# A change to a kernel

A Trainium2 kernel in raw Bass. Each change is traced through the code before it is run; then its result is given, and at the end why.

## The inputs

From the reference program:

~~~python
D_MODEL = 1024
BATCH = 1
SEQ = 256
DEPTH = 1
DEC_BATCH = 8
DEC_SEQ = 1
PAST_LEN = 1024
PAGE_SIZE = 128
SSD_EXPAND = 2
D_INNER = SSD_EXPAND * D_MODEL
SSD_HEAD_DIM = 64
SSD_HEADS = D_INNER // SSD_HEAD_DIM
SSD_GROUPS = 8
SSD_HEADS_PER_GROUP = SSD_HEADS // SSD_GROUPS
D_STATE = 128
CONV_W = 4
CONV_DIM = D_INNER + 2 * SSD_GROUPS * D_STATE
SSD_CHUNK = 128
ATT_HEADS = 16
ATT_HEAD_DIM = 64
ATT_WIDTH = ATT_HEADS * ATT_HEAD_DIM
KV_HEADS = 4
KV_REP = ATT_HEADS // KV_HEADS
IDX_HEADS = 8
IDX_DIM = 64
TOPK_KEYS_MAX = 256
Q_BLOCK = 128
NUM_BUCKETS = 32
MAX_DISTANCE = 128
PEER_HEADS = 8
PEER_N_KEYS = 128
PEER_EXPERTS = PEER_N_KEYS * PEER_N_KEYS
PEER_KEY_DIM = 256
PEER_HALF = PEER_KEY_DIM // 2
PEER_TOPK = 16
PEER_BLOCK = 128
EPS = 1e-6
IN_SPLITS = (D_INNER, CONV_DIM, SSD_HEADS,
             ATT_WIDTH, KV_HEADS * ATT_HEAD_DIM, KV_HEADS * ATT_HEAD_DIM,
             IDX_HEADS * IDX_DIM, IDX_DIM, IDX_HEADS,
             D_MODEL, D_MODEL)
~~~

The reference program's inputs, by name, type and shape:

~~~text
x_prompt: float32 [1, 256, 1024]
x_sample: float32 [8, 1, 1024]
cache_k: float32 [1, 80, 128, 4, 64]
cache_v: float32 [1, 80, 128, 4, 64]
cache_idx_k: float32 [1, 80, 128, 64]
state_ssm: float32 [1, 8, 32, 64, 128]
state_conv: float32 [1, 8, 3, 4096]
page_table: int32 [8, 8]
rel_bias: float32 [32, 16]
norm1_g: float32 [1, 1024]
w_in: float32 [1, 1024, 10344]
conv_w: float32 [1, 4, 4096]
conv_b: float32 [1, 4096]
dt_bias: float32 [1, 32]
a_log: float32 [1, 32]
d_skip: float32 [1, 32]
ssd_norm_g: float32 [1, 2048]
q_norm_g: float32 [1, 64]
k_norm_g: float32 [1, 64]
w_branch_a: float32 [1, 2048, 1024]
w_branch_b: float32 [1, 1024, 1024]
w_out: float32 [1, 1024, 1024]
norm2_g: float32 [1, 1024]
peer_wq: float32 [1, 1024, 2048]
peer_keys: float32 [1, 2, 8, 128, 128]
peer_u: float32 [1, 16384, 1024]
peer_v: float32 [1, 16384, 1024]
~~~

## The kernel

This version passes the check below. Parts that the changes do not touch are left out, as marked.

~~~python
from contextlib import ExitStack
import concourse.bass as bass
from concourse import mybir
import numpy as np
ALU = mybir.AluOpType
ACT = mybir.ActivationFunctionType
AX = mybir.AxisListType
F32 = mybir.dt.float32
I32 = mybir.dt.int32
U32 = mybir.dt.uint32
P = 128
D_MODEL, D_INNER, CONV_DIM = 1024, 2048, 4096
KD = D_MODEL // P
# ... lines 14 to 21 left out
HEADS, KVH, REP, HD = 16, 4, 4, 64
IH = 8
SSDH, GROUPS, NST = 32, 8, 128
# ... lines 25 to 49 left out
def tensors(nc, ctx, **shapes):
    return [ctx.enter_context(nc.sbuf_tensor(n, [s[0], *s[1:]], F32)) for n, s in shapes.items()]
# ... lines 52 to 56 left out
def signals(nc, ctx, prefix=""):
# ... lines 58 to 66 left out
def norm_in(nc, k):
    with ExitStack() as ctx:
        sem = signals(nc, ctx)
        xsq, g1, rms = tensors(nc, ctx, n1_xsq=(P, KD, T), n1_g=(P, KD), n1_rms=(P, T))
        ps = ctx.enter_context(nc.psum_tensor("n1_ps", [P, 512], F32))
# ... lines 72 to 107 left out
class Projection:
    def __init__(self, nc, ctx, k):
# ... lines 110 to 114 left out
        self.ps = ctx.enter_context(nc.psum_tensor("pi_ps", [P, BANKS, 512], F32))
# ... lines 116 to 135 left out
    def evacuate(self, act, n):
# ... lines 137 to 140 left out
        elif n < GATE0:
# ... lines 142 to 145 left out
            act.activation(self.raw[:, s, 3:3 + TP], self.ps[:, n % BANKS, 0:TP], ACT.Copy)
            act.activation(self.blocks(s)[:, :, 3], self.ps[:, n % BANKS, TP:T], ACT.Copy
# ... lines 148 to 154 left out
    def convolve(self, dve, n):
# ... lines 156 to 166 left out
        dve.tensor_scalar(cv, self.raw[:, s, 0:CV], self.cw[:, i, 0:1], self.cb[:, i:i + 1], ALU.mult, ALU.add
                          ).then_inc(self.tap, 1)
        for j in range(1, CW):
            dve.wait_ge(self.tap, i * (CW - 1) + j)
            dve.scalar_tensor_tensor(out=cv, in0=self.raw[:, s, j:j + CV], scalar=self.cw[:, i, j:j + 1], in1=cv,
                                     op0=ALU.mult, op1=ALU.add
# ... lines 173 to 188 left out
class LastGates:
    SLOTS = 3
    def __init__(self, nc, ctx, k):
        self.k = k
        self.w, = tensors(nc, ctx, lg_w=(P, self.SLOTS, KD * P))
        self.ps = ctx.enter_context(nc.psum_tensor("lg_ps", [P, 512], F32))
# ... lines 195 to 224 left out
def project_attention(nc, k):
    with ExitStack() as ctx:
# ... lines 227 to 253 left out
        def _(act):
# ... lines 255 to 260 left out
            with act.Fori(0, N_ATT // WSLOTS) as i:
                for s in range(WSLOTS):
                    act.wait_ge(pj.multiplied, i * WSLOTS + s + 1)
                    act.activation(k.att[:, bass.ds(i * WSLOTS + s, 1), :], pj.ps[:, s % BANKS:s % BANKS + 1, 0:T],
                                   ACT.Copy).then_inc(pj.evacuated, 1)
            act.wait_ge(pj.multiplied, N_ATT + 1)
            act.activation(k.misc[:], pj.ps[:, N_ATT % BANKS, 0:T], ACT.Copy).then_inc(pj.evacuated, 1)
# ... lines 268 to 275 left out
def prepare_attention(nc, k, tiles):
    with ExitStack() as ctx:
# ... lines 278 to 280 left out
        ps = ctx.enter_context(nc.psum_tensor("pa_ps", [P, 2, 512], F32))
        tr = ctx.enter_context(nc.psum_tensor("pa_tr", [P, 3, 512], F32))
        pt = ctx.enter_context(nc.psum_tensor("pa_pt", [P, 512], F32))
# ... lines 284 to 311 left out
        def _(act):
            def square(n):
                if n >= 2:
                    act.wait_ge(summed, n - 1)
                act.activation(sq[:, n % 2], k.att[:, n, :], ACT.Square).then_inc(squared, 1)
            square(0)
            square(1)
            for n in range(NQ + NK):
# ... lines 320 to 327 left out
                if n + 2 < NQ + NK:
                    square(n + 2)
# ... lines 330 to 374 left out
def choose_prompt(nc, k, tiles):
    TAIL = 4
    with ExitStack() as ctx:
# ... lines 378 to 381 left out
        ps = ctx.enter_context(nc.psum_tensor("cp_ps", [P, 4, 512], F32))
        weighed, multiplied, rectified, added, cut, found, replaced, masked, final = (sem("cp_" + n) for n in (
            "w", "mm", "relu", "add", "cut", "max", "rep", "mask", "final"))
# ... lines 385 to 417 left out
        def _(dve):
            dve.tensor_scalar(iw[:], k.mnat[:, :, IW_P:IW_P + IH], IH ** -0.5, None, ALU.mult).then_inc(weighed, 1)
            dve.wait_ge(weighed, 1)
            for n, (i, h) in enumerate(steps):
# ... lines 422 to 426 left out
                else:
                    dve.wait_ge(added, n)
                    dve.scalar_tensor_tensor(out=s, in0=r[:, n % 4, 0:width(i)], scalar=iw[:, i, h:h + 1], in1=s,
                                             op0=ALU.mult, op1=ALU.add).then_inc(added, 1)
# ... lines 431 to 464 left out
def score_sample(nc, k):
    with ExitStack() as ctx:
# ... lines 467 to 470 left out
        tr = ctx.enter_context(nc.psum_tensor("cs_tr", [P, 2, 512], F32))
        small = ctx.enter_context(nc.psum_tensor("cs_small", [P, 512], F32))
        ps = ctx.enter_context(nc.psum_tensor("cs_ps", [P, 3, 512], F32))
# ... lines 474 to 512 left out
        def _(act):
            for b in range(TS):
# ... lines 515 to 517 left out
                act.activation(ikt[:, b % 2, :], tr[:, b % 2, :], ACT.Copy).then_inc(copied, 1)
# ... lines 519 to 539 left out
def attend_prompt(nc, k, tiles):
    NL, NPR, LAG_T, LAG_O = 3, 4, 2, 3
    with ExitStack() as ctx:
        sem = signals(nc, ctx)
        lg, pr, prt, st = tensors(nc, ctx, ap_l=(P, NL, TP), ap_p=(P, NPR, TP), ap_pt=(P, 2, TP), ap_st=(P, NPR, 4))
        psl = ctx.enter_context(nc.psum_tensor("ap_psl", [P, 2, 512], F32))
        pst = ctx.enter_context(nc.psum_tensor("ap_pst", [P, 2, 512], F32))
        pso = ctx.enter_context(nc.psum_tensor("ap_pso", [P, 2, 512], F32))
# ... lines 548 to 611 left out
        def _(dve):
            for m in range(N + 1):
                if m < N:
# ... lines 615 to 622 left out
                    dve.tensor_tensor_reduce(lg[:, m % NL, 0:w], psl[:, m % 2, 0:w], k.negp[:, i, 0:w], 1.0, LOW,
                                             ALU.add, ALU.max, s[:, 0:1]).then_inc(maxed, 1)
# ... lines 625 to 647 left out
        def _(act):
            for m in range(N + LAG_O):
# ... lines 650 to 657 left out
                if 0 <= n < N:
# ... lines 659 to 662 left out
                    act.activation(prt[:, n % 2, 0:w], pst[:, n % 2, 0:w], ACT.Copy).then_inc(copied, 1)
                n = m - LAG_O
                if n >= 0:
# ... lines 666 to 668 left out
                    act.activation(k.yatt[rows, 4 * j + r, i * P:(i + 1) * P], pso[rows, n % 2, 0:P], ACT.Copy
# ... lines 670 to 673 left out
def time_steps(nc, k, tiles):
    NP_, ALL = 2 * SSDH, 2 * SSDH + TS
    with ExitStack() as ctx:
        sem = signals(nc, ctx)
        bias, alog, x, a, e, u, l, seg, both = tensors(nc, ctx, **{"ts_" + n: (P, ALL) for n in "bias alog x a e u l".split()},
                                                       ts_seg=(P, NP_), ts_both=(P, 2 * TS))
        spread, = tensors(nc, ctx, ts_spread=(P, D_INNER))
        ps = ctx.enter_context(nc.psum_tensor("ts_ps", [P, 512], F32))
        px = ctx.enter_context(nc.psum_tensor("ts_px", [P, 512], F32))
# ... lines 683 to 692 left out
            for n in tiles:
                k.proj.load(sp, n + WSLOTS)
        @block.vector
        def _(dve):
            dve.memset(x[:], 0.0).then_inc(cleared, 1)
            dve.wait_ge(cleared, 1)
            dve.wait_ge(c_loaded, 64)
            dve.tensor_tensor(x[:, 0:NP_].rearrange("p (c h) -> p c h", c=2), k.mnat[:, :, DT_P:P],
                              bias[:, 0:NP_].rearrange("p (c h) -> p c h", c=2), ALU.add)
            dve.tensor_tensor(x[rows, NP_:ALL], k.misc[rows, TP:T], bias[rows, NP_:ALL], ALU.add).then_inc(step_v, 1)
            dve.wait_ge(step_a, 2)
            dve.tensor_scalar(u[:], e[:], 1.0, None, ALU.add).then_inc(step_v, 1)
            dve.wait_ge(step_v, 2)
            dve.scalar_tensor_tensor(out=a[:], in0=u[:], scalar=-1.0, in1=e[:], op0=ALU.add, op1=ALU.subtract
                                     ).then_inc(step_v, 1)
            dve.wait_ge(step_v, 3)
            dve.reciprocal(e[:], u[:]).then_inc(step_v, 1)
            dve.wait_ge(step_v, 4)
            dve.tensor_tensor(e[:], a[:], e[:], ALU.mult).then_inc(step_v, 1)
            dve.wait_ge(step_a, 3)
            dve.wait_ge(step_v, 5)
            dve.tensor_tensor(l[:], l[:], e[:], ALU.subtract).then_inc(step_v, 1)
            dve.wait_ge(step_v, 6)
            dve.scalar_tensor_tensor(out=k.dt[:], in0=x[:], scalar=0.0, in1=l[:], op0=ALU.max, op1=ALU.add
                                     ).then_inc(step_v, 1)
            dve.wait_ge(step_a, 4)
            dve.wait_ge(step_v, 7)
            dve.scalar_tensor_tensor(out=k.dA[:], in0=k.dt[:], scalar=-1.0, in1=alog[:], op0=ALU.mult, op1=ALU.mult
                                     ).then_inc(step_v, 1)
            dve.tensor_copy(both[rows, 0:TS], k.dt[rows, NP_:ALL]).then_inc(step_v, 1)
            dve.wait_ge(cumulated, 1)
            dve.tensor_scalar(k.nac[:], ps[:, 0:NP_], -1.0, None, ALU.mult).then_inc(step_v, 1)
            dve.wait_ge(step_v, 10)
            dve.tensor_tensor(seg[:], k.nac[:], ps[:, NP_:2 * NP_], ALU.add).then_inc(step_v, 1)
            dve.wait_ge(step_a, 6)
            dve.tensor_tensor(k.dec[:], seg[:], k.dt[:, 0:NP_], ALU.mult).then_inc(last, 1)
            dve.wait_ge(widened, 1)
            dve.tensor_copy(k.ex[:], px[:, 0:KI * 2 * TS].rearrange("p (c n) -> p c n", c=KI)).then_inc(last, 1)
            dve.wait_ge(last, 2)
        @block.scalar
        def _(act):
            act.wait_ge(step_v, 1)
            act.activation(a[:], x[:], ACT.Abs).then_inc(step_a, 1)
            act.wait_ge(step_a, 1)
            act.activation(e[:], a[:], ACT.Exp, scale=-1.0).then_inc(step_a, 1)
            act.wait_ge(step_v, 2)
            act.activation(l[:], u[:], ACT.Ln).then_inc(step_a, 1)
            act.wait_ge(c_loaded, 64)
            act.activation(alog[:], alog[:], ACT.Exp).then_inc(step_a, 1)
            act.wait_ge(step_v, 9)
            act.activation(both[rows, TS:2 * TS], k.dA[rows, NP_:ALL], ACT.Exp).then_inc(step_a, 1)
            act.wait_ge(step_v, 11)
            act.activation(seg[:], seg[:], ACT.Exp).then_inc(step_a, 1)
            act.activation(k.etot[:], ps[:, NP_:2 * NP_], ACT.Exp).then_inc(step_a, 1)
            for n in tiles:
                k.proj.evacuate(act, n)
            act.wait_ge(step_a, 7)
        @block.tensor
        def _(pe):
            for n in tiles:
                k.proj.multiply(pe, n)
            pe.wait_ge(step_v, 8)
            pe.matmul(ps[:, 0:NP_], k.tri, k.dA[:, 0:NP_], start=True, stop=True)
            pe.matmul(ps[:, NP_:2 * NP_], k.ones, k.dA[:, 0:NP_], start=True, stop=True).then_inc(cumulated, 1)
            pe.wait_ge(step_v, 9)
            pe.wait_ge(step_a, 5)
            for c in range(KI):
                mm = pe.matmul(px[:, c * 2 * TS:(c + 1) * 2 * TS], spread[rows, c * P:(c + 1) * P], both[rows, :],
                               start=True, stop=True, tile_position=(DT_P, 0))
            mm.then_inc(widened, 1)
def ssd_chunk(nc, k, c):
    t0 = c * P
    with ExitStack() as ctx:
        sem = signals(nc, ctx, f"sc{c}_")
        xdt, xdec, bnat, cb, lm, em, mx, ea, ce = tensors(
            nc, ctx, **{f"sc{c}_{n}": s for n, s in dict(
                xdt=(P, D_INNER), xdec=(P, D_INNER), bnat=(P, GROUPS, P), cb=(P, GROUPS, P), lm=(P, 2, 4, P),
                em=(P, 2, 4, P), mx=(P, 2, 4, P), ea=(P, 2, 4, P), ce=(P, 2, 4, P)).items()})
        if c:
            sq, = tensors(nc, ctx, sn_sq=(P, 2, 2, T))
# ... lines 773 to 779 stand in the diff
             "hsc", "hout"))
        squared, normsummed, sums_out, stored = (sem(n) for n in ("nsq", "nsum", "nout", "store"))
        block = ctx.enter_context(nc.Block())
        heads = lambda a, h0, n: a[:, c * SSDH + h0:c * SSDH + h0 + n]
        @block.tensor
        def _(pe):
            for n in range(6):
                if n >= 2:
                    pe.wait_ge(drained_v, n - 1)
                for i in range(4):
                    mm = pe.transpose(tr[:, n % 2, i * P:(i + 1) * P], k.xbc[:, 4 * n + i, t0:t0 + P], k.ident)
                mm.then_inc(turned, 1)
            for n in range(2):
                pe.wait_ge(drained_a, n + 1)
                for i in range(4):
                    g = 4 * n + i
                    mm = pe.matmul(tr[:, n, i * P:(i + 1) * P], k.xbc[:, KI + g, t0:t0 + P],
                                   k.xbc[:, KI + GROUPS + g, t0:t0 + P], start=True, stop=True)
                mm.then_inc(crossed, 1)
            def outputs(g):
                pe.wait_ge(mixed, g + 1)
                if c:
                    pe.wait_ge(carried, g + 1)
                if g >= 2:
                    pe.wait_ge(y_skip, g - 1)
                for r in range(4):
                    h = 4 * g + r
                    o = py[r % 2 * HD:r % 2 * HD + HD, g % 2, r // 2 * P:(r // 2 + 1) * P]
                    mm = pe.matmul(o, xdt[:, h * HD:(h + 1) * HD], mx[:, g % 2, r, :], start=True, stop=c == 0)
                    if c:
                        mm = pe.matmul(o, k.hT[:, h * HD:(h + 1) * HD], ce[:, g % 2, r, :], start=False, stop=True)
                mm.then_inc(y_done, 1)
            def norm_sum(g):
                if not c or not 0 <= g < GROUPS:
                    return
                pe.wait_ge(squared, g + 1)
                if g < 2:
                    pe.wait_ge(crossed_out, 2)
                else:
                    pe.wait_ge(sums_out, g - 1)
                for i in range(2):
                    mm = pe.matmul(tr[:, g % 2, 0:T], k.ones, sq[:, g % 2, i, :], start=i == 0, stop=i == 1)
                mm.then_inc(normsummed, 1)
            def cumulate(g):
                if g == GROUPS:
                    return
                if g >= 2:
                    pe.wait_ge(lm_ready, g - 1)
                    if c:
                        pe.wait_ge(ea_ready, g - 1)
                for r in range(4):
                    dah = heads(k.dA, 4 * g + r, 1).broadcast_to([P, P])
                    mm = pe.matmul(pl[:, g % 2, r, :], dah, k.tri, start=True, stop=True)
# ... lines 833 to 850 stand in the diff
            for n in range(2):
                act.wait_ge(turned, 5 + n)
                act.activation(bnat[:, 4 * n:4 * n + 4, :].rearrange("p g n -> p (g n)"), tr[:, n, :], ACT.Copy
                               ).then_inc(drained_a, 1)
            for n in range(2):
                act.wait_ge(crossed, n + 1)
                act.activation(cb[:, 4 * n:4 * n + 4, :].rearrange("p g n -> p (g n)"), tr[:, n, :], ACT.Copy
                               ).then_inc(crossed_out, 1)
            def square(g):
                if c and 0 <= g < GROUPS:
                    act.wait_ge(y_out, g + 1)
                    if g >= 2:
                        act.wait_ge(normsummed, g - 1)
                    act.activation(sq[:, g % 2], k.Y[:, 2 * g:2 * g + 2, :], ACT.Square).then_inc(squared, 1)
            def sums(g):
                if c and 0 <= g < GROUPS:
                    act.wait_ge(normsummed, g + 1)
                    act.activation(k.rms[:, g, :], tr[:, g % 2, 0:T], ACT.Copy).then_inc(sums_out, 1)
            for g in range(GROUPS):
                act.wait_ge(lm_ready, g + 1)
                if c:
                    if g >= 2:
                        act.wait_ge(carried, g - 1)
                    act.activation(ea[:, g % 2], pl[:, g % 2], ACT.Exp).then_inc(ea_ready, 1)
                if g >= 2:
                    act.wait_ge(mixed, g - 1)
                for r in range(4):
                    e = act.activation(em[:, g % 2, r, :], lm[:, g % 2, r, :], ACT.Exp, bias=heads(k.nac, 4 * g + r, 1))
# ... lines 879 to 890 stand in the diff
        def _(dve):
            if c == 0:
                dve.tensor_copy(k.Y[:, :, TP:T], k.ys[:])
            for n in range(4):
                dve.wait_ge(turned, n + 1)
                for out, f in ((xdt, k.dt), (xdec, k.dec)):
                    o = dve.tensor_tensor(out[:, n * 512:(n + 1) * 512].rearrange("p (h d) -> p h d", d=HD),
                                          tr[:, n % 2, :].rearrange("p (h d) -> p h d", d=HD),
                                          heads(f, 8 * n, 8).unsqueeze(2).broadcast_to([P, 8, HD]), ALU.mult)
                o.then_inc(drained_v, 1)
            def finish(g):
                dve.wait_ge(y_done, g + 1)
                if g:
                    dve.wait_ge(y_out, g)
                for i in range(2):
                    o = dve.scalar_tensor_tensor(out=k.Y[:, 2 * g + i, t0:t0 + P], in0=k.xbc[:, 2 * g + i, t0:t0 + P],
                                                 scalar=k.dskip[:, 2 * g + i:2 * g + i + 1],
                                                 in1=py[:, g % 2, i * P:(i + 1) * P], op0=ALU.mult, op1=ALU.add)
                o.then_inc(y_skip, 1)
                if c:
                    hg = k.hT[:, g * 4 * HD:(g + 1) * 4 * HD]
                    dve.wait_ge(h_done, g + 1)
                    dve.tensor_tensor(hg.rearrange("p (h d) -> p h d", d=HD), hg.rearrange("p (h d) -> p h d", d=HD),
# ... lines 914 to 920 stand in the diff
            for g in range(GROUPS):
                dve.wait_ge(cumulated, g + 1)
                if g >= 2:
                    dve.wait_ge(em_ready, g - 1)
                dve.tensor_tensor(lm[:, g % 2], pl[:, g % 2], k.negt.unsqueeze(1).broadcast_to([P, 4, P]), ALU.add
# ... lines 926 to 933 stand in the diff
                    dve.tensor_tensor(ce[:, g % 2], ea[:, g % 2], ct, ALU.mult).then_inc(carried, 1)
# ... lines 935 to 940 stand in the diff
            @block.sync
            def _(sp):
                sp.wait_ge(h_out, GROUPS)
                sp.dma_start(k.o_ssm_p[:], k.hT[:]).then_inc(stored, 16)
                sp.wait_ge(stored, 16)
class SampleState:
    SLOTS, UNITS, CT, GT = 3, 2 * TS, KI // 2, GROUPS // 2
    def __init__(self, nc, ctx, k):
        self.k = k
        self.h, self.dtx, self.y, self.junk, self.skip = tensors(
            nc, ctx, ss_h=(P, self.SLOTS, KI, NST), ss_dtx=(P, KI, TS), ss_y=(P, KI, TS), ss_junk=(P, 4, NST),
            ss_skip=(P, KI, TS))
        self.pb = ctx.enter_context(nc.psum_tensor("ss_pb", [P, self.GT, NST], F32))
        self.pc = ctx.enter_context(nc.psum_tensor("ss_pc", [P, self.GT, NST], F32))
        sem = signals(nc, ctx, "ss_")
        self.loaded = [sem(f"ld{s}") for s in range(self.SLOTS)]
        self.stored = [sem(f"st{s}") for s in range(self.SLOTS)]
        self.scaled, self.b_ready, self.c_ready, self.faded, self.updated, self.read, self.closing = (
            sem(n) for n in ("dtx", "b", "c", "fade", "upd", "read", "close"))
        self.new = k.xbc[:, 0:KI, SAMP0:CV:4]
    def load(self, sp, b):
        s = b % self.SLOTS
        if b >= self.SLOTS:
            sp.wait_ge(self.stored[s], 16 * (b // self.SLOTS))
            sp.wait_ge(self.read, (b - self.SLOTS + 1) * KI)
        sp.dma_start(self.h[:, s], self.k.d_state[b]).then_inc(self.loaded[s], 16)
    def store(self, sp, b):
        sp.wait_ge(self.updated, KI * (b + 1))
        sp.dma_start(self.k.o_ssm_s[b], self.h[:, b % self.SLOTS]).then_inc(self.stored[b % self.SLOTS], 16)
    def all_stored(self, sp):
        for s in range(self.SLOTS):
            sp.wait_ge(self.stored[s], 16 * len(range(s, TS, self.SLOTS)))
    def spread(self, pe, u):
        k, at = self.k, SAMP0 + 4 * (u // 2)
        for out, first, ready, free in ((self.pb, KI, self.b_ready, self.updated),
                                        (self.pc, KI + GROUPS, self.c_ready, self.read)):
            if u:
                pe.wait_ge(free, u * self.CT)
            for i in range(self.GT):
                g = first + u % 2 * self.GT + i
                mm = pe.transpose(out[:, i, :], k.xbc[:, g, at:at + 1].broadcast_to([P, P]), k.ident)
            mm.then_inc(ready, 1)
    def fade(self, act, u):
        b, k = u // 2, self.k
        act.wait_ge(self.loaded[b % self.SLOTS], 16 * (b // self.SLOTS + 1))
        for i in range(self.CT):
            c = u % 2 * self.CT + i
            h = self.h[:, b % self.SLOTS, c, :]
            act.activation(h, h, ACT.Copy, scale=k.ex[:, c, TS + b:TS + b + 1]).then_inc(self.faded, 1)
    def update(self, dve, u):
        b, k = u // 2, self.k
        if u == 0:
            dve.tensor_tensor(self.dtx[:], self.new, k.ex[:, :, 0:TS], ALU.mult).then_inc(self.scaled, 1)
            dve.wait_ge(self.scaled, 1)
        dve.wait_ge(self.b_ready, u + 1)
        for i in range(self.CT):
            c = u % 2 * self.CT + i
            h = self.h[:, b % self.SLOTS, c, :]
            dve.wait_ge(self.faded, u * self.CT + i + 1)
            dve.scalar_tensor_tensor(out=h, in0=self.pb[:, i // 2, :], scalar=self.dtx[:, c, b:b + 1], in1=h,
                                     op0=ALU.mult, op1=ALU.add).then_inc(self.updated, 1)
        dve.wait_ge(self.c_ready, u + 1)
        for i in range(self.CT):
            c, n = u % 2 * self.CT + i, u * self.CT + i
            dve.wait_ge(self.updated, n + 1)
            if n >= 4:
                dve.wait_ge(self.read, n - 3)
            dve.tensor_tensor_reduce(self.junk[:, n % 4], self.h[:, b % self.SLOTS, c, :], self.pc[:, i // 2, :],
                                     1.0, 0.0, ALU.mult, ALU.add, self.y[:, c, b:b + 1]).then_inc(self.read, 1)
    def finish(self, dve):
        k = self.k
        dve.tensor_tensor(self.skip[:], self.new, k.dskip[:].unsqueeze(2).broadcast_to([P, KI, TS]), ALU.mult
                          ).then_inc(self.closing, 1)
        dve.wait_ge(self.closing, 1)
        dve.wait_ge(self.read, TS * KI)
        dve.tensor_tensor(self.skip[:], self.skip[:], self.y[:], ALU.add).then_inc(self.closing, 1)
        dve.wait_ge(self.closing, 2)
        dve.tensor_tensor(k.ys[:], self.skip[:], k.zs[:, :, TP:T], ALU.mult).then_inc(self.closing, 1)
        dve.wait_ge(self.closing, 3)
def attend_sample(nc, k):
    NG, GP = KV_SLOTS, KV_PAGES
    with ExitStack() as ctx:
# ... lines 1023 to 1027 left out
        tr = ctx.enter_context(nc.psum_tensor("as_tr", [P, 2, 512], F32))
        pl = ctx.enter_context(nc.psum_tensor("as_pl", [P, 3, 512], F32))
# ... lines 1030 to 1044 left out
        after = [[]] * VK + [[0, 1]] + shares(range(2, N_LAST), TS)
# ... lines 1046 to 1166 left out
        def _(act):
            for n in range(4 * PAGES):
# ... lines 1169 to 1171 left out
                act.activation(kt[:, n % 4, :], tr[:, n % 2, :], ACT.Copy).then_inc(copied, 1)
# ... lines 1173 to 1181 left out
            for n in range(2):
                act.wait_ge(p_turned, n + 1)
                act.activation(prt[:, 4 * n:4 * n + 4, :], tr[:, n, :].rearrange("p (a n) -> p a n", n=P), ACT.Copy
                               ).then_inc(p_copied, 1)
            act.wait_ge(p_turned, 3)
            act.activation(pdt[:], tr[0:TS, 0, 0:P], ACT.Copy).then_inc(p_copied, 2)
# ... lines 1188 to 1193 left out
        def _(dve):
# ... lines 1195 to 1213 left out
            dve.tensor_tensor(st[:, 6:7], st[:, 4:5], st[:, 5:6], ALU.add).then_inc(maxed, 1)
# ... lines 1215 to 1222 left out
            ssd.finish(dve)
# ... lines 1224 to 1236 left out
def merge(nc, k):
    KB, SLOTS = KI + KD, 3
    with ExitStack() as ctx:
# ... lines 1240 to 1243 left out
        pa = ctx.enter_context(nc.psum_tensor("mg_pa", [P, 2, 512], F32))
        pb = ctx.enter_context(nc.psum_tensor("mg_pb", [P, 2, 512], F32))
        po = ctx.enter_context(nc.psum_tensor("mg_po", [P, 2, 512], F32))
        pn = ctx.enter_context(nc.psum_tensor("mg_pn", [P, 512], F32))
        w_loaded = [sem(f"w{s}") for s in range(SLOTS)]
        wo_loaded = [sem(f"wo{s}") for s in range(4)]
        multiplied, gated, summed, out_done, added = (sem(n) for n in ("mm", "gate", "sum", "out", "add"))
# ... lines 1251 to 1302 left out
        def _(act):
            for g in range(GROUPS):
# ... lines 1305 to 1315 left out
        def _(dve):
            dve.wait_ge(g_loaded, 16)
            for g in range(GROUPS):
# ... lines 1319 to 1325 left out
            for n in range(KD):
# ... lines 1327 to 1333 left out
                dve.tensor_tensor(merged[:, n, :], part[:, n % 2, 0], part[:, n % 2, 1], ALU.add).then_inc(summed, 1)
            for n in range(KD):
                dve.wait_ge(out_done, n + 1)
                dve.tensor_tensor(k.xT[:, n, :], k.xT[:, n, :], po[:, n % 2, 0:T], ALU.add).then_inc(added, 1)
            dve.wait_ge(added, KD)
def peer(nc, k):
# ... lines 1340 to 1343 left out
    with ExitStack() as ctx:
# ... lines 1345 to 1358 left out
        qps = ctx.enter_context(nc.psum_tensor("pq_ps", [P, BANKS, 512], F32))
        ps = ctx.enter_context(nc.psum_tensor("pe_ps", [P, 2, 2, PK], F32))
        ps_s = ctx.enter_context(nc.psum_tensor("pe_pss", [P, 4, PK], F32))
        ph = ctx.enter_context(nc.psum_tensor("pe_ph", [P, KD, P], F32))
        acc = ctx.enter_context(nc.psum_tensor("pe_acc", [P, KD, P], F32))
        accs = (acc, ph, acc)
# ... lines 1365 to 1386 left out
        def _(pe):
# ... lines 1388 to 1414 left out
            def turn(n):
# ... lines 1416 to 1419 left out
                for c in range(KD):
                    h = k.hN[:, c, n * P:(n + 1) * P] if n < 2 else hrep[:, c, :]
                    mm = pe.transpose(ph[:, c, :], h, k.ident)
# ... lines 1423 to 1461 left out
        def _(act):
# ... lines 1463 to 1467 left out
            def query(n):
                act.wait_ge(multiplied, n + 1)
                act.activation(k.pq[:, n, :], qps[:, n % BANKS, 0:T], ACT.Copy).then_inc(evacuated, 1)
# ... lines 1471 to 1473 left out
            def scores(h):
                act.wait_ge(scored, h + 1)
                act.activation(s[:, 0:2, 2 * h:2 * h + 2, :], ps[:], ACT.Copy).then_inc(kept, 1)
                act.wait_ge(scored_s, h + 1)
                act.activation(s[0:TS, 2, 2 * h:2 * h + 2, :], ps_s[0:TS, 0:2, :], ACT.Copy).then_inc(kept_s, 1)
            def turn(n):
                act.wait_ge(h_turned, n + 1)
                act.activation(hnat[:, n, :], ph[:].rearrange("p c d -> p (c d)"), ACT.Copy).then_inc(h_read, 1)
# ... lines 1482 to 1491 left out
            def weigh(n, i):
# ... lines 1493 to 1498 left out
                act.activation(wt[:, r:r + 1], gl[:, r:r + 1], ACT.Copy, scale=g).then_inc(weighed, 1)
                act.wait_ge(weighed, at + 1)
                out, mask = (dg[:, r, :], k.ident) if n < 2 else (dg[:, r, 0:TS], k.own_h)
                act.activation(out, mask, ACT.Copy, scale=wt[:, r:r + 1]).then_inc(diagonal, 1)
            def finish(n):
                t0, m = TILES[n]
                act.wait_ge(accumulated, BEFORE[n] + LOOPS[n] * RING)
                if n:
                    act.wait_ge(y_out, 16 * n)
                act.activation(y[0:m, :], accs[n][0:m].rearrange("p c d -> p (c d)"), ACT.Copy).then_inc(y_read, 1)
                act.wait_ge(y_read, n + 1)
                act.dma_start(k.o_y[t0:t0 + m, :], y[0:m, :]).then_inc(y_out, 16)
            act.wait_ge(chosen, 1)
            for n in range(3):
                if n == 2:
                    act.wait_ge(moved, 32)
                for i in range(LOOPS[n] * RING):
# ... lines 1516 to 1526 left out
                    if n and i == 1:
                        finish(n - 1)
            finish(2)
# ... lines 1530 to 1566 left out
        def _(dve):
# ... lines 1568 to 1593 left out
            def choose(c):
# ... lines 1595 to 1602 left out
                one(dve.tensor_tensor(cand[0:m, h0:h1].rearrange("p h (i j) -> p h i j", j=TOPK),
                                      v4[:, :, 0, :].unsqueeze(3).broadcast_to([m, H, TOPK, TOPK]),
                                      v4[:, :, 1, :].unsqueeze(2).broadcast_to([m, H, TOPK, TOPK]), ALU.add))
                yield
                settled()
                sums = [cand[0:m, h, :] for h in range(h0, h1)]
                yield from largest(sums, [tv[0:m, h, :] for h in range(h0, h1)],
# ... lines 1610 to 1624 left out
                for which, (f, e) in enumerate(((fa, e1), (fb, e2))):
# ... lines 1626 to 1641 left out
                    for a, b in parts:
                        to = slice((h0 + a) * TOPK, (h0 + b) * TOPK)
                        one(dve.tensor_reduce(e[0:m, to], eq[0:m, to], AX.X, ALU.add))
                        yield
                settled()
                dve.scalar_tensor_tensor(out=idx[0:m, n, at], in0=e1[0:m, at], scalar=float(PK), in1=e2[0:m, at],
                                         op0=ALU.mult, op1=ALU.add).then_inc(indexed, 1)
                dve.wait_ge(indexed, c + 1)
                dve.wait_ge(subtracted, c + 1)
            def weights(c):
# ... lines 1652 to 1657 left out
                one(dve.tensor_reduce(gsm[0:m, 0:H], g3, AX.X, ALU.add))
# ... lines 1659 to 1663 left out
            def dot(n, i):
# ... lines 1665 to 1669 left out
                dve.tensor_tensor_reduce(uv[:, r, 0:D_MODEL], uv[:, r, 0:D_MODEL], hnat[:, n, :], 1.0, 0.0,
                                         ALU.mult, ALU.add, a[:, r:r + 1]).then_inc(dotted, 1)
# ... lines 1672 to 1701 left out
        nc, ctx, att=(P, N_ATT, T), ikd=(P, T), vnat=(P, 2, 2 * P), vnew=(TS, 2 * P), paged=(P, TS * PAGES * HD))
# ... lines 1703 to 1708 left out
        nc, ctx, pa_g=(P, 2), pa_rel=(NB, HEADS), pa_hot=(NB, BIAS_N))
# ... lines 1710 to 1723 left out
def build(nc, ins, outs):
# ... lines 1725 to 1735 left out
    with ExitStack() as ctx:
# ... lines 1737 to 1742 left out
        with ExitStack() as first:
# ... lines 1744 to 1751 left out
            k.Y, k.rms = tensors(nc, first, Y=(P, KI, T), rms=(P, GROUPS, T))
            with ExitStack() as ssd:
                k.hT, = tensors(nc, ssd, hT=(P, D_INNER))
# ... lines 1755 to 1858 left out
~~~

## The check

Each version is built for the chip and then run in the instruction-level simulator with its race detector on. The run must end, and the outputs must be finite and agree with the reference within bounds. A version can fail by a data race, a semaphore race, a deadlock, NaN or inf, wrong values, a read of memory that it has not written, or a refusal by the build. The simulator fills memory that was never written with NaN and refuses most reads of bytes that still belong to an earlier tile.

## Change 1, to the kernel above

~~~diff
--- before.py
+++ after.py
@@ -773,7 +773,7 @@
         tr = ctx.enter_context(nc.psum_tensor(f"sc{c}_tr", [P, 2, 512], F32))
         pl = ctx.enter_context(nc.psum_tensor(f"sc{c}_pl", [P, 2, 4, P], F32))
         py = ctx.enter_context(nc.psum_tensor(f"sc{c}_py", [P, 2, 512], F32))
-        ph = ctx.enter_context(nc.psum_tensor(f"sc{c}_ph", [P, 512], F32))
+        ph = ctx.enter_context(nc.psum_tensor(f"sc{c}_ph", [P, 2, 512], F32))
         (turned, drained_v, drained_a, crossed, crossed_out, cumulated, lm_ready, ea_ready, em_ready, mixed,
          carried, y_done, y_skip, y_out, h_done, h_scaled, h_out) = (sem(n) for n in (
              "turn", "drv", "dra", "cross", "crossout", "cum", "lm", "ea", "em", "mix", "ce", "y", "yskip", "yout", "h",
@@ -833,18 +833,18 @@
                 mm.then_inc(cumulated, 1)
             cumulate(0)
             for g in range(GROUPS):
-                norm_sum(g - 3)
+                norm_sum(g - 4)
                 if g:
                     outputs(g - 1)
                 cumulate(g + 1)
-                if g:
-                    pe.wait_ge(h_out, g)
-                else:
+                if g == 0:
                     pe.wait_ge(drained_v, 4)
-                pe.matmul(ph[:, 0:4 * HD], bnat[:, g, :], xdec[:, g * 4 * HD:(g + 1) * 4 * HD],
+                if g >= 2:
+                    pe.wait_ge(h_out, g - 1)
+                pe.matmul(ph[:, g % 2, 0:4 * HD], bnat[:, g, :], xdec[:, g * 4 * HD:(g + 1) * 4 * HD],
                           start=True, stop=True).then_inc(h_done, 1)
             outputs(GROUPS - 1)
-            for g in range(GROUPS - 3, GROUPS):
+            for g in range(GROUPS - 4, GROUPS):
                 norm_sum(g)
         @block.scalar
         def _(act):
@@ -879,12 +879,12 @@
                 e.then_inc(em_ready, 1)
                 if c == 0:
                     act.wait_ge(h_done, g + 1)
-                    act.activation(k.hT[:, g * 4 * HD:(g + 1) * 4 * HD], ph[:, 0:4 * HD], ACT.Copy).then_inc(h_out, 1)
-                sums(g - 4)
-                square(g - 2)
-            for g in range(GROUPS, GROUPS + 4):
-                sums(g - 4)
-                square(g - 2)
+                    act.activation(k.hT[:, g * 4 * HD:(g + 1) * 4 * HD], ph[:, g % 2, 0:4 * HD], ACT.Copy).then_inc(h_out, 1)
+                sums(g - 5)
+                square(g - 3)
+            for g in range(GROUPS, GROUPS + 5):
+                sums(g - 5)
+                square(g - 3)
             if c:
                 act.wait_ge(sums_out, GROUPS)
         @block.vector
@@ -914,7 +914,7 @@
                                       heads(k.etot, 4 * g, 4).unsqueeze(2).broadcast_to([P, 4, HD]), ALU.mult
                                       ).then_inc(h_scaled, 1)
                     dve.wait_ge(h_scaled, g + 1)
-                    dve.tensor_tensor(hg, hg, ph[:, 0:4 * HD], ALU.add).then_inc(h_out, 1)
+                    dve.tensor_tensor(hg, hg, ph[:, g % 2, 0:4 * HD], ALU.add).then_inc(h_out, 1)
                 dve.wait_ge(y_skip, g + 1)
                 yg = k.Y[:, 2 * g:2 * g + 2, t0:t0 + P]
                 dve.tensor_tensor(yg, yg, k.zs[:, 2 * g:2 * g + 2, t0:t0 + P], ALU.mult).then_inc(y_out, 1)
@@ -926,8 +926,8 @@
                                   ).then_inc(lm_ready, 1)
                 if g == 0:
                     dve.wait_ge(crossed_out, 2)
-                if g:
-                    finish(g - 1)
+                if g >= 2:
+                    finish(g - 2)
                 if c:
                     dve.wait_ge(ea_ready, g + 1)
                     ct = k.xbc[:, KI + GROUPS + g, t0:t0 + P].unsqueeze(1).broadcast_to([P, 4, P])
@@ -935,6 +935,7 @@
                 dve.wait_ge(em_ready, g + 1)
                 dve.tensor_tensor(mx[:, g % 2], em[:, g % 2], cb[:, g, :].unsqueeze(1).broadcast_to([P, 4, P]),
                                   ALU.mult).then_inc(mixed, 1)
+            finish(GROUPS - 2)
             finish(GROUPS - 1)
             dve.wait_ge(y_out, GROUPS)
         if c:
~~~

### Trace

1. The hunks in order.
 - `ph` grows from `[P, 512]` to `[P, 2, 512]`, from one PSUM bank to two.
 - PE: `norm_sum(g - 3)` becomes `norm_sum(g - 4)`. The wait `h_out >= g` for g≥1 becomes `h_out >= g - 1` for g≥2. The state matmul writes `ph[:, g % 2, 0:256]`. The tail norm sums run from 4 instead of 5.
 - ACT: the c=0 copy reads `ph[:, g % 2, ...]`. `sums(g - 4)`/`square(g - 2)` become `sums(g - 5)`/`square(g - 3)`, and the tail runs g=8..12.
 - DVE: the c=1 state add reads `ph[:, g % 2, ...]`. `finish(g - 1)` becomes `finish(g - 2)` from g=2, and `finish(GROUPS - 2)` is added after the loop.

2. Space. One bank holds 512 fp32 per partition, and there are eight. `tr` takes 2, `pl` (2×4×128 fp32) 2, `py` 2 and `ph` now 2, which is 8. Is another PSUM tensor alive around `ssd_chunk`? The printed body uses neither `k.proj` nor `LastGates` nor `SampleState`. `Projection` has BANKS banks, and `peer` holds 6 banks plus BANKS, so BANKS is at most 2. At BANKS=2, `Projection` beside the former seven would already have been nine. A one-bank holder such as `lg_ps` is not excluded by arithmetic, since the context lines of `build` are left out. No printed line keeps it open here.

3. `ph` slots. Group g writes slot g%2, each slot a full bank. At g=0 and g=1 the slots are fresh. At g=2, `pe.wait_ge(h_out, g - 1)` asks for 1, so group 0 has been read. At g=5 it asks for 4 (groups 0..3), and at g=7 for 6 (groups 0..5). Each time the last reader of the slot, g-2, is done. Readers wait `h_done >= g + 1`, and PE matmuls complete in program order, so that count names group g. PE writing slot 1 while ACT or DVE reads slot 0 touches different banks, which the Trainium skill's PSUM page permits. `start=True` clears bits only in its own bank.

4. Operands of the state matmul. Does dropping a wait expose `bnat` or `xdec`? `bnat` is covered by the earlier `drained_a` waits for 1 and 2. `xdec` is covered by `drained_v >= 4`, still executed at g=0. The same wait covers `xdt` for `outputs(0)` at trip 1.

5. The DVE delay and the two-slot buffers. At trip g, DVE writes `mx[:, g % 2]` and, for c=1, `ce[:, g % 2]`; `outputs(g - 2)` last read them. Before those writes, formerly `finish(g - 1)` supplied `y_done >= g`. Now `finish(g - 2)` waits `y_done >= g - 1`, meaning `outputs(0..g-2)` are complete. At g=2 it needs y_done 1, at g=7 y_done 6 (outputs(5), same slot). It precedes both writes, so the margin is exact but sufficient. Trips 0 and 1 use fresh slots.

6. `py`. `outputs(g)` overwrites `py[:, g % 2]` after `y_skip >= g - 1`, so `finish(g - 2)` has read the slot. Could this now deadlock? `outputs(g)` also needs `mixed >= g + 1`, produced at the end of DVE trip g, where `finish(g - 2)` has already run. `finish(g - 2)` needs `outputs(g - 2)`, issued in PE trip g-1 before `cumulate(g)`, and DVE trip g has already waited for that cumulate. No cycle.

7. c=0 chain. ACT trip g waits `h_done >= g + 1`. PE trip g needs first `mixed >= g` (DVE trip g-1), `lm_ready >= g`, and `h_out >= g - 1` (ACT trip g-2). All are earlier trips. Trip 0: cumulate(0), cumulate(1), state matmul; ACT copies. Trip 7: h_out 6 comes from ACT trip 5. The final c=0 `h_out` values are not waited inside the block; the next chunk reads `hT` only after this Block ends, and group 7's copy had no waiter before either. The exit's code is not printed.

8. c=1 chain. Here `h_out` comes from `finish`. PE trip g needs h_out g-1, so `finish(g - 2)` in DVE trip g. That trip needs cumulated g+1 (PE trip g-1), y_done g-1 (PE trip g-1) and h_done g-1 (PE trip g-2). Was the one-bank wait's removal needed here? Under the old `h_out >= g`, PE trip 1 would need finish(0), now in DVE trip 2, which needs cumulate(2), issued earlier in PE trip 1; either way there is no blockage. At PE trip 7, h_out 6 is finish(5) in DVE trip 7, which needs cumulate(7) and outputs(5), both in PE trip 6.

9. `hT` for c=1. `finish(g)` scales group g in place only after `y_done >= g + 1`, so `outputs(g)` has read the old state. `outputs(g + 1)` may overlap but reads disjoint columns. The scale and add are separated by `h_scaled >= g + 1`, and the in-order finishes keep that count exact.

10. Norm pipeline in the loop. ACT trip g runs `sums(g - 5)`, which needs `norm_sum(g - 5)`, issued at the start of PE trip g-1. `square(g - 3)` needs y_out g-2 from `finish(g - 3)` in DVE trip g-1, before the `lm_ready` that ACT trip g already met. It also needs normsummed g-4, again `norm_sum(g - 5)`. PE's `norm_sum(g - 4)` at trip g needs `square(g - 4)` (ACT trip g-1) and `sums(g - 6)` (ACT trip g-1). At g=4, `norm_sum(0)` needs `square(0)` from ACT trip 3, which needs finish(0) from DVE trip 2. All references point backward.

11. Tails. PE in-loop norm sums are 0..3, tail 4..7: each once. ACT in-loop sums 0..2, squares 0..4; its tail runs sums(3)/square(5), sums(4)/square(6), sums(5)/square(7), sums(6), sums(7). Tail `norm_sum(4)` needs square(4), done in trip 7. `norm_sum(5)` needs square(5) and sums(3), both at g=8. `norm_sum(6)` needs square(6) and sums(4) from g=9; `norm_sum(7)` needs square(7) and sums(5) from g=10. DVE's finish(6) and finish(7) need outputs(6), outputs(7); outputs(7) needs y_skip 6, from finish(5) in trip 7, and mixed and carried 8, set before the tail. `sums_out` reaches 8.

12. Slots of the norm path. `sq[:, g % 2]` is rewritten after normsummed g-1, so group g-2 was consumed. `tr[:, g % 2]` is rewritten after sums_out g-1, so `sums(g - 2)` was read; the first two wait `crossed_out >= 2`. The later distance changes none of these counts.

13. Weighing. Every moved consumer keeps a line that orders it. The riskiest access is DVE's write of `mx`/`ce` one finish later, closed by `dve.wait_ge(y_done, g + 1)` inside `finish(g - 2)`. What remains is the full use of eight banks, resting on unseen context lifetimes. The forecast is a pass.

Verdict before the run: it passes the check (chance of passing: 90 in 100).

### Result

The version passed the check. It also gave the right result on a Trainium2 chip.

## Why change 1 passed

A near version failed with a data race:

~~~text
PsumBankConflict: PSUM bank conflict (core 0): PE WRITE(sc0_ph) and the earlier Activation READ(sc0_ph) both use PSUM bank 6, partitions 0-31, and nothing orders them: the earlier instruction is Activation instruction #477 and engine PE is only synchronized with Activation instructions through #476.
Prior Instruction I-7715 : ACT Activation wait:S[sc0_h]>=1 out=[dt.float32@hT_set:[[2048, 128], [1, 256]]] in=[dt.float32@sc0_ph_set:[[512, 128], [1, 256]], 0, 1, 0] func=ActivationFunctionType.Copy  update:S[sc0_hout]++1
[cut]
~~~

From that version to this one:

~~~diff
--- before.py
+++ after.py
@@ -774,5 +774,5 @@
         pl = ctx.enter_context(nc.psum_tensor(f"sc{c}_pl", [P, 2, 4, P], F32))
         py = ctx.enter_context(nc.psum_tensor(f"sc{c}_py", [P, 2, 512], F32))
-        ph = ctx.enter_context(nc.psum_tensor(f"sc{c}_ph", [P, 2, 4 * HD], F32))
+        ph = ctx.enter_context(nc.psum_tensor(f"sc{c}_ph", [P, 2, 512], F32))
         (turned, drained_v, drained_a, crossed, crossed_out, cumulated, lm_ready, ea_ready, em_ready, mixed,
          carried, y_done, y_skip, y_out, h_done, h_scaled, h_out) = (sem(n) for n in (
@@ -842,5 +842,5 @@
                 if g >= 2:
                     pe.wait_ge(h_out, g - 1)
-                pe.matmul(ph[:, g % 2, :], bnat[:, g, :], xdec[:, g * 4 * HD:(g + 1) * 4 * HD],
+                pe.matmul(ph[:, g % 2, 0:4 * HD], bnat[:, g, :], xdec[:, g * 4 * HD:(g + 1) * 4 * HD],
                           start=True, stop=True).then_inc(h_done, 1)
             outputs(GROUPS - 1)
@@ -880,5 +880,5 @@
                 if c == 0:
                     act.wait_ge(h_done, g + 1)
-                    act.activation(k.hT[:, g * 4 * HD:(g + 1) * 4 * HD], ph[:, g % 2, :], ACT.Copy).then_inc(h_out, 1)
+                    act.activation(k.hT[:, g * 4 * HD:(g + 1) * 4 * HD], ph[:, g % 2, 0:4 * HD], ACT.Copy).then_inc(h_out, 1)
                 sums(g - 5)
                 square(g - 3)
@@ -915,5 +915,5 @@
                                       ).then_inc(h_scaled, 1)
                     dve.wait_ge(h_scaled, g + 1)
-                    dve.tensor_tensor(hg, hg, ph[:, g % 2, :], ALU.add).then_inc(h_out, 1)
+                    dve.tensor_tensor(hg, hg, ph[:, g % 2, 0:4 * HD], ALU.add).then_inc(h_out, 1)
                 dve.wait_ge(y_skip, g + 1)
                 yg = k.Y[:, 2 * g:2 * g + 2, t0:t0 + P]
~~~

It could most easily have broken at the state matmul. After the change PE writes group g once `pe.wait_ge(h_out, g - 1)` is met, so group g-1 may still be being read by the Activation copy (c=0) or by DVE's add (c=1). The line that keeps this legal is `nc.psum_tensor(f"sc{c}_ph", [P, 2, 512], F32)`: 512 fp32 fill a 2 KiB bank, so `g % 2` picks a bank, and the wait covers group g-2, the last user of that bank.

The near version has the same wait but `[P, 2, 4 * HD]`: 2 × 256 fp32, or 2048 bytes, so both slots lie in one bank. The message names PE's write and Activation #477's read of `sc0_ph` in bank 6. That read waits for `S[sc0_h]>=1` and starts at offset 0, so it is group 0's copy. The PE write is likely group 1's matmul, which has no `h_out` wait; the message does not print it. Disjoint columns did not help.

The deciding rule is in the message and in the Trainium skill's PSUM page: two engines must be ordered per bank and 32-partition quadrant, not by address. That page measured matmul writes against ScalarE reads of one bank raising an error even at disjoint columns. The near version on a chip is not run.

The trace in hindsight. Step 3 decided it: it gives each `ph` slot "a full bank", checks that `h_out >= g - 1` frees slot g-2, and rests the remaining overlap on "different banks", which is exactly what the near version lacked. Step 13 ranks the `mx`/`ce` write as riskiest; step 5 closes it correctly through `y_done`, while the near run points to `ph`.

Steps 2 and 13 left the full use of eight banks open because lines of `build` are left out; the pass settles that the PSUM allocation fits. The end of the Block, left open in step 7, caused no reported race. The norm counts of steps 10 to 12 recount correctly: in-loop sums 0 to 2, squares 0 to 4, norm sums 0 to 3.

To carry over. When a PSUM buffer is split into two slots and the wait is loosened by one group, compute the byte size of a slot: if both slots fall in one 2 KiB bank on the same partitions, the write of one still needs ordering against another engine's read of the other.
